# A change to a kernel

A Trainium2 kernel in Tile. Each change is traced through the code before it is run; then its result is given, and at the end why.

## The inputs

From the reference program:

~~~python
D_MODEL = 2048
BATCH = 1
SEQ = 256
DEPTH = 1
BRANCH_WIDTH = 1024
N_BRANCH = 3
GLA_HEADS = 4
GLA_DK = 128
GLA_DV = 256
GLA_RANK = 16
GLA_TAU = 16.0
GLA_CHUNK = 64
SWA_Q_HEADS = 16
SWA_KV_HEADS = 2
SWA_HEAD_DIM = 64
SWA_WINDOW = 128
MOBA_HEADS = 8
MOBA_HEAD_DIM = 128
MOBA_BLOCK = 256
MOBA_TOPK = 3
MOBA_Q_CHUNK = 16
DEEPNORM_ALPHA = (2 * DEPTH) ** 0.25
DEEPNORM_BETA = (8 * DEPTH) ** -0.25
LN_EPS = 1e-5
RMS_EPS = 1e-6
IN_SPLITS = (
    GLA_HEADS * GLA_DK, GLA_HEADS * GLA_DK, GLA_HEADS * GLA_DV, GLA_RANK, BRANCH_WIDTH,
    SWA_Q_HEADS * SWA_HEAD_DIM, SWA_KV_HEADS * SWA_HEAD_DIM, SWA_KV_HEADS * SWA_HEAD_DIM, BRANCH_WIDTH,
    MOBA_HEADS * MOBA_HEAD_DIM, MOBA_HEADS * MOBA_HEAD_DIM, MOBA_HEADS * MOBA_HEAD_DIM, BRANCH_WIDTH,
    N_BRANCH * D_MODEL,
)
VALUE_SEGMENTS = (2, 7, 11)
D_IN = sum(IN_SPLITS)
_first_inputs = first_inputs
_narrow_inputs = first_inputs
MIX_WIDTH = D_MODEL
CONV_CH = MIX_WIDTH // 2
CONV_GROUPS = 8
CHUNK = 64
def setup_inputs(seed=0):
    out = dict(first_inputs(seed))
    for name, value in second_inputs(seed + 1).items():
        if name != "x":
            out[name + "_2"] = value
    for name, value in third_inputs(seed + 2).items():
        if name != "x":
            out[name + "_3"] = value
    return out
def setup_inputs(seed=0):
    import zlib
    import numpy as np
    out = dict(_drawn_inputs(seed))
    spreads = {}
    factors = {'swa_sinks': 3.647, 'b_i_3': 6.288}
    for name, (base, spread) in spreads.items():
        noise = np.random.default_rng([zlib.crc32(name.encode()), seed]).standard_normal(out[name].shape)
        drawn = base * np.exp(spread * noise) if base else spread * noise
        out[name] = __import__('jax').numpy.asarray(drawn.astype(out[name].dtype))
    for name, factor in factors.items():
        out[name] = (out[name] * factor).astype(out[name].dtype)
    return out
~~~

## The kernel

This version passes the check below. Parts that the changes do not touch are left out, as marked.

~~~python
import math
from contextlib import ExitStack
import numpy as np
import concourse.bass as bass
import concourse.tile as tile
from concourse import mybir
F32 = mybir.dt.float32
F32R = mybir.dt.float32r
I32 = mybir.dt.int32
AF = mybir.ActivationFunctionType
ALU = mybir.AluOpType
AX = mybir.AxisListType
D = 2048
T = 256
KT = 16
# ... lines 16 to 18 left out
def _units(w):
    K, C = w.shape
    v = w.reshape(K // 256, 2, 128, C // 512, 512).transpose(3, 0, 2, 1, 4)
    return v.reshape(-1, 128, 1024)
def _units_n(w, n):
    K, C = w.shape
    kk = 1024 // n
    v = w.reshape(K // (128 * kk), kk, 128, n).transpose(0, 2, 1, 3)
    return v.reshape(-1, 128, 1024)
def _narrow(w, n=32):
    K, c = w.shape
    o = np.zeros((128, K // 128, n), np.float32)
    o[:, :, :c] = w.reshape(K // 128, 128, c).transpose(1, 0, 2)
    return o.reshape(128, -1)
# ... lines 33 to 38 left out
    return np.take(w, order, axis=axis).reshape(s)
def _constants():
    i = np.arange(128)
    f = []
    f.append(np.eye(128))
    tri = (i[:, None] <= i[None, :]).astype(np.float32)
    f.append(tri)
    f.append(tri / 16.0)
    cm = np.where(i[None, :] <= i[:, None], 0.0, NEG)
    up = np.where(i[None, :] > i[:, None], 0.0, NEG)
    f.append(np.concatenate([cm, np.zeros((128, 128)), cm], 1))
    f.append(np.concatenate([cm, up, cm], 1))
    f.append(np.concatenate([np.full((128, 1), 0.0), np.full((128, 1), -0.5),
                             np.full((128, 1), 1.0), np.zeros((128, 1)),
                             np.ones((128, 128)), np.full((128, 128), 1.0 / 1024)], 1))
    cf = np.concatenate(f, 1).astype(np.float32)
    m = []
    for hs in LEVELS:
        seg = i // (2 * hs)
        first = (i % (2 * hs)) < hs
        m.append((seg[:, None] == seg[None, :]) & first[:, None] & ~first[None, :])
    m.append(np.eye(128, dtype=bool))
    return cf, np.concatenate(m, 1).astype(np.int32)
ORDER2 = (("c", 0), ("c", 1), ("q", 0), ("q", 1), ("z", 0), ("z", 1))
NARROW2 = 8 * sum({"c": 2, "q": 3, "z": 1}[kind] for kind, c in ORDER2[:ORDER2.index(("q", 0)) + 1])
# ... lines 64 to 72 left out
CF, CI = _constants()
CF_IDENT, CF_TRI, CF_TRIG, CF_CAUS, CF_SWA, CF_MISC = 0, 128, 256, 384, 768, 1152
def pack(inp):
# ... lines 76 to 78 left out
    a["x_t"] = np.ascontiguousarray(x.reshape(T, KT, 128).transpose(2, 1, 0)).reshape(128, KT * T)
    a["x"] = x.reshape(2, 128, D)
    a["cf"] = CF
# ... lines 82 to 87 left out
    u = [_units(aq), _units(ak), _units(av), _units(_pair_heads(bq, 1)),
         _units_n(np.concatenate([bk, bv], 1), 256),
         _units(cq), _units(ck), _units(cv), _units(ag), _units(_pair_heads(bg, 1)), _units(cg)]
    for m in range(4):
        for n in range(3):
            u.append(_units(mg[:, n * D + m * 512: n * D + m * 512 + 512]))
            u.append(_units(wb[n][:, m * 512:(m + 1) * 512]))
# ... lines 95 to 102 stand in the diff
                              _cols(g["ln_g"][0]), _cols(g["ln_b"][0])], 1)
    a["sinks"] = g["swa_sinks"]
    a["ln_r"] = np.concatenate([g["ln_g"], g["ln_b"]], 0)
    w = g["w_in_2"][0]
    cval, cgate, qw, kw, vw, zw = [w[:, i * 1024:(i + 1) * 1024] for i in range(6)]
    of = {"c": (cgate, cval), "q": (qw, kw, vw), "z": (zw,)}
    u = [_units(m[:, c * 512:c * 512 + 512]) for kind, c in ORDER2 for m in of[kind]]
    wo = g["w_out_2"][0]
    u += [_units(wo[:1024, :1536]), _units(wo[1024:, :1536]), _units(wo[:, 1536:])]
    wgu, wd = g["w_gate_up_2"][0], g["w_down_2"][0]
    for kind, f in _ffn_order(SUPER2):
        if kind == "up":
            u += [_units(wgu[:, f * 512:f * 512 + 512]), _units(wgu[:, 5632 + f * 512:5632 + f * 512 + 512])]
        else:
            u.append(_units(wd[SUPER2[f][0] * 512:(SUPER2[f][-1] + 1) * 512]))
    a["w2"] = np.concatenate(u, 0)
    a["w2n"] = _narrow(w[:, 6144:6160])
    dw = g["conv_dw_w_2"][0]
    gw = g["gdn_conv_w_2"][0]
    a["v2"] = np.concatenate([dw.reshape(31, 8, 128).transpose(2, 1, 0).reshape(128, 248),
                              gw.reshape(4, 24, 128).transpose(2, 1, 0).reshape(128, 96),
                              _cols(g["conv_dw_b_2"][0]), _cols(g["conv_ln_g_2"][0]), _cols(g["conv_ln_b_2"][0]),
                              _cols(g["gdn_norm_w_2"][0]), _cols(g["ln1_g_2"][0]), _cols(g["ln1_b_2"][0]),
                              _cols(g["ln2_g_2"][0]), _cols(g["ln2_b_2"][0])], 1)
    a["gdn_s"] = np.concatenate([g["gdn_A_log_2"], g["gdn_dt_bias_2"]], 1)
    a["ln1_r_2"] = np.concatenate([g["ln1_g_2"], g["ln1_b_2"]], 0)
    a["ln2_r_2"] = np.concatenate([g["ln2_g_2"], g["ln2_b_2"]], 0)
# ... lines 130 to 136 stand in the diff
    u += [_units(wo[:1536, :1536]), _units(wo[1536:, :1536]), _units(wo[:, 1536:])]
    wu, wd = g["w_up_3"][0], g["w_down_3"][0]
    for kind, f in _ffn_order(SUPER3):
        if kind == "up":
            u.append(_units(wu[:, f * 512:f * 512 + 512]))
# ... lines 142 to 148 stand in the diff
    a["bif"] = np.concatenate([g["b_i_3"], g["b_f_3"]], 1)
    a["lam"] = np.concatenate([g["lam_q1_3"], g["lam_k1_3"], g["lam_q2_3"], g["lam_k2_3"]], 1)
    i = np.arange(128, dtype=np.float32)
    d = i[:, None] - i[None, :]
    a["dist"] = np.concatenate([d, d + 128, d], 1)
    a["ln1_r_3"] = np.concatenate([g["ln1_g_3"], g["ln1_b_3"]], 0)
    a["ln2_r_3"] = np.concatenate([g["ln2_g_3"], g["ln2_b_3"]], 0)
# ... lines 156 to 179 left out
class Event(Side):
    def __init__(self):
        super().__init__(None, 0.0)
    def set(self, at):
        self.done, self.ready = True, at
FUNC_SET = {AF.Exp: 0, AF.Ln: 1, AF.Sigmoid: 2, AF.Silu: 3, AF.Sqrt: 4}
class Builder:
    RAW, HL, AHEAD, WINDOW = 5, 4, 3, 4
# ... lines 188 to 194 stand in the diff
    NSPLIT = (1, 1, 2, 2, 2, 2, 2, 2, 2)
    HOP, LAG, FILL, BANKS = 0.3, 3.0, 2.0, 4
    def __init__(self, ctx, tc, ap):
        self.tc, self.ap = tc, ap
        self.nc = Engines(self, tc.nc)
        self.clk = {"P": 0.0, "V": 0.0, "A": 0.0, "G": 0.0}
# ... lines 201 to 212 left out
        self.units, self.i_dma, self.i_split, self.i_use = [], 0, 0, 0
        self.live, self.hl, self.used = {}, {}, {}
    def account(self, key, op, a, k):
        out = a[0] if a else k["out"]
        n = out.free_size()
        ins = [x for x in list(a[1:]) + [k.get("in_"), k.get("in0"), k.get("in1"), k.get("in_values")] if isinstance(x, bass.AP)]
# ... lines 219 to 229 left out
        elif key == "A":
            c = (0.05 if psum else 0.093) + 0.000834 * n + 0.09 * sum(isinstance(k.get(i), bass.AP) for i in ("bias", "scale"))
            if k.get("accum_out") is not None:
                c += 0.093
            fn = FUNC_SET.get(a[2]) if op == "activation" else None
# ... lines 235 to 242 left out
        else:
            c = 0.1 + 0.0022 * n + (0.4 if k.get("op") == ALU.pow else 0.0)
# ... lines 245 to 251 left out
        self.clk[key] = max(self.clk[key], ready) + c
        if s is not None:
            s.ready = self.clk[key] + self.HOP
    def can(self, s):
        e, now = s.next, self.clk["P"]
# ... lines 257 to 259 left out
        if e == "F":
            return max(s.ready if s.key != "V" else 0.0, self.clk["V"]) <= now + self.FILL
        if e == "*":
            return s.ready <= now + 0.3 and min(self.clk["A"], self.clk["V"]) <= min(now + lag, self.hold)
        return (s.ready <= now + 0.3 or s.key == e) and self.clk[e] <= min(now + lag, self.hold)
    def free_bank(self):
        return sum(s.holds for s in self.urgent + self.sides) < self.BANKS
    def advance(self, s):
        self.pick = "V" if s.next in ("V", "F") or (s.next == "*" and self.clk["V"] < self.clk["A"]) else "A"
        self.cur, before = s, self.cur
# ... lines 270 to 296 left out
    def tick(self):
        while True:
            moved = False
            for s in self.active():
                self.start(s)
                if not s.done and not s.blocked() and s.next is not None and self.can(s):
                    self.advance(s)
                    moved = True
            self.sweep()
            if not moved:
                return
    def wait(self, *sides):
        while not all(s.done for s in sides):
            self.tick()
# ... lines 311 to 316 left out
            best = min(act, key=lambda s: max(s.ready, self.clk["P" if s.next == "P" else "A" if s.next in "A*" else
                                                                 "G" if s.next == "G" else "V"]))
            if best.next == "P":
                self.clk["P"] = max(self.clk["P"], best.ready)
            self.advance(best)
            self.sweep()
    def _add(self, q, gen):
        s = Side(gen, self.clk["P"] + self.HOP)
# ... lines 325 to 332 left out
    def copy(self, out, in_, scale=None):
        if self.pick == "V":
            if scale is None:
                self.nc.vector.tensor_copy(out, in_)
            else:
                self.nc.vector.tensor_scalar(out, in_, scale, None, op0=ALU.mult)
        elif scale is None:
            self.nc.scalar.copy(out, in_)
        else:
            self.nc.scalar.activation(out, in_, AF.Copy, scale=scale)
# ... lines 343 to 351 left out
    def const(self, shape, dt=F32, tag=None):
        n = self.name("cst")
        return self.pc.tile(shape, dt, name=n, tag=tag or n)
    def bank(self):
        return self.pm.tile([128, 512], F32, name=self.name("mb"), tag="mb")
# ... lines 357 to 359 left out
    def prefetch(self, upto):
        while self.i_dma < upto:
            src, n = self.units[self.i_dma]
# ... lines 363 to 366 left out
    def get(self, more=True):
        u = self.i_use
        self.i_use += 1
        if more:
            self.ahead(u, u + self.AHEAD + 1)
        hi, lo, at = self.hl.pop(u)
        self.clk["P"] = max(self.clk["P"], at)
        return hi, lo, u
    def ahead(self, u, upto):
        nc, N = self.nc, len(self.units)
        self.prefetch(min(N, self.i_split + self.RAW))
        while self.i_split < min(N, upto) and not (
                self.slow and self.i_split > u or self.press and self.urgent and self.i_split > u + self.NEAR):
            t, n = self.live.pop(self.i_split)
# ... lines 381 to 389 stand in the diff
        self.base = 0.0
    def done_with(self, u):
        self.used[u] = self.clk["P"]
    def gemm_b(self, x, evict, nk=KT, cols=512, k0=0):
# ... lines 394 to 402 stand in the diff
            hi, lo, u = self.get()
            for kk in range(per):
                xh, xl = x(k0 + k)
                i = 0
# ... lines 407 to 414 stand in the diff
                            self.tick()
# ... lines 416 to 421 stand in the diff
        self.base = 0.0
        self.tick()
    def gemm_a(self, x, evict, nk=KT, k0=0, tail=0):
        banks = [[self.bank()], [self.bank() for _ in range(2 if tail else 1)]]
        n = nk // 2
        def part(i, hl, kk, tb, half=None):
            k = 2 * i + kk
            xh, xl = x(k0 + k)
            ts = slice(tb * 128, tb * 128 + 128)
            w = 512 // len(banks[tb])
            for j in range(len(banks[tb])) if half is None else (half,):
                c = kk * 512 + j * w
                for t, (xt, wt) in enumerate(((xh, hl[0]), (xh, hl[1]), (xl, hl[0]))):
                    self.nc.tensor.matmul(banks[tb][j][:, 0:w], xt[:, ts], wt[:, c:c + w], start=(k == 0 and t == 0),
                                          stop=(k == nk - 1 and t == 2), skip_group_check=True)
                self.tick()
        for i in range(n - tail):
            hl = self.get()
# ... lines 440 to 442 left out
            self.done_with(hl[2])
        if tail:
            u = self.i_use
            self.ahead(u + tail, u + tail)
            hls = [self.get(more=False) for i in range(tail)]
# ... lines 448 to 450 left out
            self.hold = self.clk["P"] + tail * 6 * 0.215 - self.HOLD
            self.evict(evict, banks[0][0], 0)
            last = self.LAST
            for i in range(tail):
                for kk in range(2):
                    part(n - tail + i, hls[i], kk, 1, None if i < tail - last else 0)
                if i < tail - last:
                    self.done_with(hls[i][2])
                    if i < tail - self.LATE:
                        self.ahead(hls[i][2] + self.HL, hls[i][2] + self.HL + 1)
            self.evict(evict, banks[1][0], 1, 0)
            for i in range(tail - last, tail):
                for kk in range(2):
                    part(n - tail + i, hls[i], kk, 1, 1)
                self.done_with(hls[i][2])
            self.hold = math.inf
            self.evict(evict, banks[1][1], 1, 256)
        else:
            self.evict(evict, banks[0][0], 0)
            self.evict(evict, banks[1][0], 1)
    def split_pages(self, n):
        return [(self.page([128, 4, 256], F32R), self.page([128, 4, 256], F32R)) for _ in range(n)]
# ... lines 473 to 475 left out
    def split(self, hi, lo, src):
        self.nc.scalar.copy(hi, src)
        self.nc.vector.tensor_tensor(lo, src, hi, op=ALU.subtract)
    class Norm:
        def __init__(self, B, h):
            self.B, self.h = B, h
            self.st = B.const([128, 2, 8, 6], tag="st")
            self.mv, self.rs, self.nm = B.small([128, 2, 2]), B.small([128, 2]), B.small([128, 2])
            self.mean, self.scale = [Event(), Event()], [Event(), Event()]
        def load(self, rows):
            B = self.B
            self.gb = [[B.page([128, 1024]) for _ in range(2)] for _ in range(2)]
            for i in range(2):
                for hf in range(2):
                    B.nc.sync.dma_start(self.gb[i][hf],
                                        rows[i:i + 1, hf * 1024:hf * 1024 + 1024].to_broadcast([128, 1024]))
        def stats(self, s, i, tb, last):
# ... lines 493 to 495 left out
            if last:
                nc.vector.bn_aggr(self.mv[:, tb, :], self.st[:, tb, :, :])
                self.mean[tb].set(B.clk["V"])
                B.base = B.clk["V"]
                B.rsqrt(self.rs[:, tb:tb + 1], self.mv[:, tb, 1:2], 1.0, 1e-5)
                self.scale[tb].set(B.clk["G"] + B.HOP)
# ... lines 502 to 504 left out
        def apply(self, tb, c0, n):
            nc = self.B.nc
            i, s = c0 // 1024, slice(c0 % 1024, c0 % 1024 + n)
# ... lines 508 to 510 left out
            nc.vector.scalar_tensor_tensor(z, z, self.mv[:, tb, 0:1], g, op0=ALU.subtract, op1=ALU.mult)
# ... lines 512 to 527 left out
    def ln_split(self, ln, gcol, bcol):
        nc, h = self.nc, ln.h
        pages = self.split_pages(4)
        of, first, sides = [None] * KT, 0, []
        moved = [Event(), Event()]
        self.press = True
        def shift(tb):
# ... lines 535 to 537 left out
            moved[tb].set(self.cur.ready)
        def scaled(tb, k0, n):
            z = h[tb][k0 // 8][:, k0 % 8 * 128:(k0 % 8 + n) * 128]
            if tb and k0 < self.ZV:
                yield ln.scale[tb]
                yield "V"
                nc.vector.tensor_scalar(z, z, ln.mv[:, tb, 0:1], ln.rs[:, tb:tb + 1], op0=ALU.subtract, op1=ALU.mult)
# ... lines 545 to 548 left out
        def tiles(k0, n):
# ... lines 550 to 555 left out
            for j in range(n):
                for tb in range(2):
                    c = (k0 % 8 + j) * 128
                    nc.tensor.transpose(b[:, j * 256 + tb * 128: j * 256 + tb * 128 + 128],
                                        h[tb][i][:, c:c + 128], self.ident)
            hi, lo = pages[k0 // 4]
            f = self.page([128, n, 256])
            yield "A"
            for j in range(n):
                k = k0 + j
                nc.scalar.activation(hi[:, k % 4, :], b[:, j * 256:j * 256 + 256], AF.Identity, bias=bcol[:, k:k + 1],
# ... lines 567 to 572 left out
            q = slice(k0 % 4, k0 % 4 + n)
            nc.vector.tensor_tensor(lo[:, q, :], f, hi[:, q, :], op=ALU.subtract)
        zs = [[None] * KT, [None] * KT]
# ... lines 576 to 589 left out
        at = self.kt_of(pages)
        def x(k):
            if not of[k].done:
                self.wait(of[k])
            if k == KT - 1:
                self.press = False
            self.clk["P"] = max(self.clk["P"], of[k].ready)
            return at(k)
        return x, sides
    def ln_residual(self, h, rows, sides):
        nc = self.nc
        for half in range(2):
            gb = [self.page([128, 1024]) for _ in range(2)]
            for i in range(2):
                nc.sync.dma_start(gb[i], rows[i:i + 1, half * 1024:half * 1024 + 1024].to_broadcast([128, 1024]))
# ... lines 605 to 607 left out
            self.cur.ready, self.cur.key = max(self.cur.ready, self.clk["P"] + 8.0), None
            for tb in range(2):
                for q in range(2):
                    s = slice(q * 512, q * 512 + 512)
                    yield "F"
                    nc.vector.tensor_tensor(h[tb][half][:, s], h[tb][half][:, s], gb[0][:, s], op=ALU.mult)
# ... lines 614 to 623 stand in the diff
        return t
    def setup(self):
        cf = self.load("cf", list(CF.shape))
        ci = self.load("ci", list(CI.shape), I32)
        self.ident = cf[:, CF_IDENT:CF_IDENT + 128]
        self.tri = cf[:, CF_TRI:CF_TRI + 128]
        self.trig = cf[:, CF_TRIG:CF_TRIG + 128]
        self.m_caus = cf[:, CF_CAUS:CF_CAUS + 384]
        self.m_swa = cf[:, CF_SWA:CF_SWA + 384]
        self.mhalf = cf[:, CF_MISC + 1:CF_MISC + 2]
        self.ones = cf[:, CF_MISC + 4:CF_MISC + 132]
        self.mean1k = cf[:, CF_MISC + 132:CF_MISC + 260]
        self.lev = [ci[:, l * 128:l * 128 + 128] for l in range(8)]
    def load_x(self):
        pages = self.split_pages(4)
        f = [self.page([128, 4, 256]) for _ in range(4)]
        for c in range(4):
            self.nc.sync.dma_start(f[c], self.ap["x_t"][:, c * 1024:(c + 1) * 1024].rearrange("p (k t) -> p k t", t=256))
            if c == 0:
                self.prefetch(1)
        self.prefetch(3)
        at, done = self.kt_of(pages), [0]
        self.slow = True
        def x(k):
            while done[0] < min(8, k // 2 + 2):
                c, q = divmod(done[0], 2)
                s = slice(q * 2, q * 2 + 2)
                self.split(pages[c][0][:, s, :], pages[c][1][:, s, :], f[c][:, s, :])
                done[0] += 1
            if self.slow and done[0] == 8:
                self.slow = False
                self.ahead(self.i_use, self.i_use + 2)
            return at(k)
        return x
    def load_h(self):
        h = [[self.page([128, 1024]) for _ in range(2)] for _ in range(2)]
        for tb in range(2):
# ... lines 661 to 663 left out
    def soft_rows(self, S, bias, sink=None, norm=True, P=None):
# ... lines 665 to 669 left out
        for tb, q in enumerate((slice(0, 128), slice(128, 384))):
# ... lines 671 to 696 left out
    def transpose_p(self, P):
        b = self.side_bank()
        for i in range(3):
            self.nc.tensor.transpose(b[:, i * 128:i * 128 + 128], P[:, i * 128:i * 128 + 128], self.ident)
        return b
    def pv(self, o, v0, v1, PT):
        nc = self.nc
        nc.tensor.matmul(o, v0, PT[:, 0:256], start=True, stop=False, skip_group_check=True)
        nc.tensor.matmul(o[:, 128:256], v1, PT[:, 256:384], start=False, stop=True, skip_group_check=True)
    def turn(self, P):
# ... lines 707 to 709 left out
        self.copy(P, b[:, 0:384])
    def attention(self, qT, kT, v0, v1, bias, out):
# ... lines 712 to 716 left out
        yield "P"
        O = self.side_bank()
        self.pv(O[:, 0:256], v0, v1, P)
        yield "*"
        self.copy(out, O[:, 0:256])
# ... lines 722 to 728 stand in the diff
        ln_g, ln_b = v1[:, 50:66], v1[:, 66:82]
# ... lines 730 to 742 stand in the diff
                b = self.side_bank()
                nc.tensor.matmul(b, alrT[:, tb * 128:tb * 128 + 128], wup, start=True, stop=True)
                yield "V"
                l = g[:, tb, :]
                nc.vector.tensor_tensor(l, b, glab, op=ALU.add)
# ... lines 748 to 753 left out
                nc.vector.scalar_tensor_tensor(l, l, 0.0, e, op0=ALU.min, op1=ALU.subtract)
        s_pre = self.add(gla_pre())
        def copy_out(dst, scale):
            def ev(b):
                for i in range(2):
                    d = dst[:, 2 * i:2 * i + 2, :]
                    s = b[i].rearrange("p (a t) -> p a t", t=256)
                    if scale is None:
                        nc.scalar.copy(d, s)
# ... lines 763 to 765 left out
        def copy_v(dst, c):
            return lambda b, tb: nc.scalar.copy(dst[tb][:, c * 512:c * 512 + 512], b)
        self.gemm_b(x, copy_out(aq, 128 ** -0.5))
        self.gemm_b(x, copy_out(ak, None))
        for c in range(2):
            self.gemm_a(x, copy_v(av, c))
        def gla_head(h, out):
# ... lines 773 to 782 left out
            nc.scalar.copy(bT, b[:, 0:256])
            at = self.scr([128, 384])
            nc.gpsimd.memset(at[:, 0:256], 0.0)
            for l, hs in enumerate(LEVELS + (0,)):
                if hs:
# ... lines 788 to 791 left out
                    nc.vector.tensor_tensor(v(E), bv, bv[:, :, hs - 1:hs].to_broadcast([128, n, 2 * hs]),
                                            op=ALU.subtract)
# ... lines 794 to 804 left out
                for tb in range(2):
                    s = slice(tb * 128, tb * 128 + 128)
                    nc.tensor.matmul(b[:, s], lhs[:, s], rhs[:, s], start=True, stop=True)
                yield "V"
                nc.vector.copy_predicated(at[:, 0:256].rearrange("p (a t) -> p a t", t=128),
# ... lines 810 to 821 left out
            self.copy(at[:, 256:384], b[:, 0:128])
            yield "P"
            o = self.side_bank()
            vs = slice(h * 256, h * 256 + 256)
            nc.tensor.matmul(o[:, 0:256], at[:, 0:128], av[0][:, vs], start=True, stop=True)
            nc.tensor.matmul(o[:, 256:512], at[:, 256:384], av[0][:, vs], start=True, stop=False)
            nc.tensor.matmul(o[:, 256:512], at[:, 128:256], av[1][:, vs], start=False, stop=True)
# ... lines 829 to 840 left out
            for hf in range(2):
                for tb in range(2):
                    nc.tensor.transpose(b[:, hf * 256 + tb * 128:hf * 256 + tb * 128 + 128],
                                        ot[tb][:, hf * 128:hf * 128 + 128], self.ident)
            yield "*"
            for hf in range(2):
                self.copy(out[:, hf, :], b[:, hf * 256:hf * 256 + 256], norm_g[:, hf:hf + 1])
        ya = [self.page([128, 4, 256]) for _ in range(2)]
        s_gla = [self.add(gla_head(h, ya[h // 2][:, (h % 2) * 2:(h % 2) * 2 + 2, :])) for h in range(4)]
        bq = [self.page([128, 4, 256]) for _ in range(2)]
        bkv = self.page([128, 2, 256])
        bv = self.page([128, 2, 128])
        for c in range(2):
            self.gemm_b(x, copy_out(bq[c], 64 ** -0.5))
        def ev_kv(b):
            nc.scalar.copy(bkv, b[0].rearrange("p (a t) -> p a t", t=256))
        self.gemm_b(x, ev_kv, cols=256)
        def swa_v():
            yield "P"
            b = self.side_bank()
            for tb in range(2):
                nc.tensor.transpose(b[:, tb * 128:tb * 128 + 128], bkv[:, 1, tb * 128:tb * 128 + 128], self.ident)
            yield "*"
            self.copy(bv, b[:, 0:256].rearrange("p (a t) -> p a t", t=128))
        s_v = self.add(swa_v())
        def swa_pair(j, out):
            PT = []
            for r in range(2):
                rows = slice(r * 64, r * 64 + 64)
                yield "P"
                S = self.side_bank()
                self.qk(S, bq[j // 4][rows, j % 4, :], bkv[rows, 0, :])
# ... lines 873 to 879 left out
            for r in range(2):
                rows = slice(r * 64, r * 64 + 64)
                self.pv(O[rows, 0:256], bv[:, 0, rows], bv[:, 1, rows], PT[r])
            yield "*"
            self.copy(out, O[:, 0:256])
        yb = [self.page([128, 4, 256]) for _ in range(2)]
        s_swa = [self.add(swa_pair(j, yb[j // 4][:, j % 4, :])) for j in range(8)]
        cq = [self.page([128, 4, 256]) for _ in range(2)]
        ck = [self.page([128, 4, 256]) for _ in range(2)]
        cv = [self.page([128, 1024]) for _ in range(2)]
        for c in range(2):
            self.gemm_b(x, copy_out(cq[c], 128 ** -0.5))
        for c in range(2):
            self.gemm_b(x, copy_out(ck[c], None))
        for c in range(2):
            self.gemm_a(x, copy_v(cv, c))
        yc = [self.page([128, 4, 256]) for _ in range(2)]
        s_mob = []
        for h in range(8):
            vs = slice(h * 128, h * 128 + 128)
# ... lines 900 to 902 left out
        def ev_gate(raw, pages):
            def ev(b):
                hi, lo = pages
                s = self.page([128, 4, 256])
                for i in range(2):
                    q = slice(2 * i, 2 * i + 2)
                    nc.scalar.activation(s[:, q, :], b[i].rearrange("p (a t) -> p a t", t=256), AF.Silu)
                for i in range(2):
                    q = slice(2 * i, 2 * i + 2)
                    nc.vector.tensor_tensor(s[:, q, :], s[:, q, :], raw[:, q, :], op=ALU.mult)
                    self.split(hi[:, q, :], lo[:, q, :], s[:, q, :])
            return ev
        for raws, need in ((ya, s_gla), (yb, s_swa), (yc, s_mob)):
            for c in range(2):
# ... lines 917 to 921 left out
                self.gemm_b(x, ev)
# ... lines 923 to 925 left out
        for m in range(4):
            acc = self.page([128, 4, 256])
            pages = self.split_pages(1)[0]
            for n in range(3):
                gate = self.page([128, 4, 256])
                def ev_m(b, n=n, m=m, gate=gate):
                    for cb in range(4):
                        c = n * 16 + m * 4 + cb
                        nc.scalar.activation(gate[:, cb, :], b[cb // 2][:, (cb % 2) * 256:(cb % 2) * 256 + 256],
                                             AF.Sigmoid, bias=b_merge[:, c:c + 1])
                self.gemm_b(x, ev_m)
                def ev_u(b, n=n, gate=gate, acc=acc, pages=pages):
                    for i in range(2):
                        q = slice(2 * i, 2 * i + 2)
# ... lines 940 to 947 left out
                self.gemm_b(y, ev_u, nk=8, k0=n * 8)
# ... lines 949 to 956 left out
    def copy_out(self, dst, scale):
        def ev(b):
            for i in range(2):
                d = dst[:, 2 * i:2 * i + 2, :]
                s = b[i].rearrange("p (a t) -> p a t", t=256)
                if scale is None:
                    self.nc.scalar.copy(d, s)
# ... lines 964 to 966 left out
    def conv4(self, dst, wcol, c0):
        nc = self.nc
        def gen(b):
            for t in range(4):
                yield "V" if t else "A"
                for cb in range(4):
                    p = b[cb // 2][:, (cb % 2) * 256:(cb % 2) * 256 + 256 - t]
                    w = wcol[:, (c0 + cb) * 4 + 3 - t:(c0 + cb) * 4 + 4 - t]
                    d = dst[:, cb, t:]
# ... lines 976 to 982 left out
    def ev_h(self, h, c, first, ln=None):
        nc = self.nc
        def ev(b, tb, c0=None):
            c1, w = c % 2 * 512 + (c0 or 0), 512 if c0 is None else 256
            s = h[tb][c // 2][:, c1:c1 + w]
# ... lines 988 to 996 left out
    def block2(self, h, x, res, store):
        nc, ap = self.nc, self.ap
        v2 = self.load("v2", list(ap["v2"].shape), tag="w")
# ... lines 1000 to 1005 left out
        gs = self.load("gdn_s", [128, 16], src=ap["gdn_s"].to_broadcast([128, 16]), tag="c3")
        ident, tri = self.ident, self.tri
        ch = [self.page([128, 4, 256]) for _ in range(2)]
        ca = [self.page([128, 4, 256]) for _ in range(2)]
# ... lines 1010 to 1023 left out
        def conv_norm(waits):
# ... lines 1025 to 1030 left out
            for k in range(8):
# ... lines 1032 to 1034 left out
                nc.vector.tensor_tensor(a, a, b[:, 0:256], op=ALU.subtract)
# ... lines 1036 to 1050 left out
            for c in range(2):
                for q in range(4):
# ... lines 1053 to 1058 left out
                    if q % 2:
                        s = slice(q - 1, q + 1)
                        nc.scalar.copy(cy[c][0][:, s, :], ca[c][:, s, :])
                        yield "V"
                        nc.vector.tensor_tensor(cy[c][1][:, s, :], ca[c][:, s, :], cy[c][0][:, s, :], op=ALU.subtract)
        s_conv = []
        def conv(c):
# ... lines 1066 to 1069 left out
            def ev_c(b):
                for i in range(2):
                    q = slice(2 * i, 2 * i + 2)
                    nc.vector.tensor_tensor(ch[c][:, q, :], ch[c][:, q, :],
                                            b[i].rearrange("p (a t) -> p a t", t=256), op=ALU.mult)
            self.gemm_b(x, ev_g)
            self.gemm_b(x, ev_c)
            s_conv.append(self.add_fill(taps(c)))
            if len(s_conv) == 2:
# ... lines 1079 to 1091 stand in the diff
            a, e, na = self.small([128, 2, 8]), self.small([128, 2, 8]), self.small([128, 8])
            nc.scalar.activation(na, gs[:, 0:8], AF.Exp)
            yield "V"
            nc.vector.tensor_tensor(a, bt[:, :, 8:16], gs[:, 8:16].unsqueeze(1).to_broadcast([128, 2, 8]), op=ALU.add)
            yield "A"
# ... lines 1097 to 1105 left out
            for tb in range(2):
                nc.tensor.matmul(b[:, tb * 8:tb * 8 + 8], tri, a[:, tb, :], start=True, stop=True)
                nc.tensor.matmul(b[:, 16 + tb * 8:24 + tb * 8], self.ones, a[:, tb, :], start=True, stop=True)
            yield "A"
            nc.scalar.copy(gc, b[:, 0:16].rearrange("p (a c) -> p a c", c=8))
            nc.scalar.copy(gl, b[:, 16:32].rearrange("p (a c) -> p a c", c=8))
            nc.scalar.activation(eg, gc, AF.Exp)
            yield "V"
            nc.vector.tensor_tensor(kd, gl, gc, op=ALU.subtract)
            yield "A"
            nc.scalar.activation(kd, kd, AF.Exp)
        def norms(c, q, k, waits):
            for s in waits:
                yield s
            hs = slice(c * 4, c * 4 + 4)
            ss = self.const([128, 2, 2, 4], tag="c6")
# ... lines 1122 to 1128 left out
            for i in range(2):
                for tb in range(2):
                    for j in range(4):
                        nc.tensor.matmul(b[:, (i * 2 + tb) * 4 + j:(i * 2 + tb) * 4 + j + 1],
                                         sq[i][:, j, tb * 128:tb * 128 + 128], self.ones[:, 0:1], start=True, stop=True)
            yield "V"
            nc.vector.tensor_scalar(ss, b[:, 0:16].rearrange("p (i a c) -> p i a c", i=2, a=2), 1e-6, None, op0=ALU.add)
            rk = self.const([128, 2, 4], tag="c7")
# ... lines 1137 to 1142 left out
            nc.vector.scalar_tensor_tensor(rowv[:, :, hs], rowv[:, :, hs], -0.5, gc[:, :, hs], op0=ALU.mult,
                                           op1=ALU.subtract)
# ... lines 1145 to 1148 left out
        def head(hd, qT, kT, vT, out):
            tbs = [slice(0, 128), slice(128, 256)]
# ... lines 1151 to 1157 left out
            for tb in range(2):
                nc.tensor.matmul(b[:, tbs[tb]], cl(rowv, tb).to_broadcast([128, 128]), ident, start=True, stop=True)
            for tb in range(2):
                nc.tensor.transpose(b[:, 256 + tb * 128:384 + tb * 128], vT[:, tbs[tb]], ident)
# ... lines 1162 to 1178 left out
            nc.scalar.copy(two(U), ident.unsqueeze(1).to_broadcast([128, 2, 128]))
            yield "P"
            b = self.side_bank()
            for tb in range(2):
                nc.tensor.transpose(b[:, tbs[tb]], N[:, tbs[tb]], ident)
                nc.tensor.transpose(b[:, 256 + tb * 128:384 + tb * 128], E[:, tbs[tb]], ident)
# ... lines 1185 to 1188 left out
            nc.scalar.copy(AT, b[:, 256:512])
            for l in range(5, -1, -1):
                yield "P"
                b = self.side_bank()
                for tb in range(2):
                    nc.tensor.matmul(b[:, tbs[tb]], N[:, tbs[tb]], U[:, tbs[tb]], start=True, stop=True)
                    nc.tensor.transpose(b[:, 256 + tb * 128:384 + tb * 128], U[:, tbs[tb]], ident)
                yield "A"
                nc.scalar.copy(WX.rearrange("p a t -> p (a t)"), b)
# ... lines 1198 to 1201 left out
                if l < self.BLOCKS:
                    yield "A"
                    hs = LEVELS[l]
                    for r in range(0, 128, 2 * hs):
                        nc.scalar.copy(two(U)[r:r + hs, :, r + hs:r + 2 * hs],
# ... lines 1207 to 1213 left out
            nc.tensor.transpose(b[:, 128:256], kT[:, 0:128], ident)
            yield "A"
            nc.scalar.copy(vk[:, 0:128], b[:, 0:128])
# ... lines 1217 to 1223 left out
            nc.scalar.copy(S1, b[:, 0:128])
            nc.scalar.copy(oo[:, 0:128], b[:, 128:256])
# ... lines 1226 to 1237 left out
            nc.scalar.copy(vn, b[:, 0:128])
# ... lines 1239 to 1258 left out
            for tb in range(2):
                nc.tensor.transpose(b[:, tbs[tb]], oo[:, tbs[tb]], ident)
            yield "A"
            nc.scalar.activation(out, b[:, 0:256], AF.Copy, scale=nw)
        yr = [self.page([128, 4, 256]) for _ in range(2)]
        s_head, s_g = [], []
        def qkv(c):
            qkv = [self.page([128, 4, 256]) for _ in range(3)]
            s_cv = []
            for i in range(3):
# ... lines 1269 to 1275 stand in the diff
                def hd(j=j):
                    yield s_n
                    yield from head(c * 4 + j, qkv[0][:, j, :], qkv[1][:, j, :], qkv[2][:, j, :], yr[c][:, j, :])
                s_head.append(self.add(hd()))
        zs = [self.page([128, 4, 256]) for _ in range(2)]
        def gate(c):
# ... lines 1282 to 1284 left out
            self.gemm_b(x, ev_z)
# ... lines 1286 to 1288 left out
        def gated(c, i):
# ... lines 1290 to 1292 left out
            q = slice(2 * i, 2 * i + 2)
            nc.vector.tensor_tensor(zs[c][:, q, :], zs[c][:, q, :], yr[c][:, q, :], op=ALU.mult)
            yield "A"
            nc.scalar.copy(gy[c][0][:, q, :], zs[c][:, q, :])
            yield "V"
            nc.vector.tensor_tensor(gy[c][1][:, q, :], zs[c][:, q, :], gy[c][0][:, q, :], op=ALU.subtract)
# ... lines 1299 to 1302 left out
        for c in range(3):
            self.gemm_a(self.kt_of(cy), self.ev_h(h, c, True), nk=8)
        self.wait(*s_gy)
        ln = self.Norm(self, h)
        for c in range(3):
            self.gemm_a(self.kt_of(gy), self.ev_h(h, c, False, ln), nk=8)
# ... lines 1309 to 1316 left out
        def act_up(g_, pages):
            def ev(b):
                for i in range(2):
                    q = slice(2 * i, 2 * i + 2)
# ... lines 1321 to 1323 left out
        def up(f):
            g_ = self.page([128, 4, 256])
            pages = self.split_pages(1)[0]
            self.gemm_b(x2, act_gate(g_))
            self.gemm_b(x2, act_up(g_, pages))
            return pages
        def end(ln):
            if store:
                ln.load(ap["ln2_r_2"])
# ... lines 1333 to 1336 left out
    def ffn(self, sup, up, h, res, end):
        ln = self.Norm(self, h)
        hid = {}
        for kind, f in _ffn_order(sup):
# ... lines 1341 to 1343 left out
            else:
# ... lines 1345 to 1348 left out
                for c in range(4):
                    if last and c == 3:
                        x = end(ln)
                    self.gemm_a(self.kt_of(pages), self.ev_h(h, c, f == 0, ln if last else None), nk=4 * len(pages),
                                tail=self.last(c) if last else 0)
        return x
    def block3(self, h, x, res):
        nc, ap = self.nc, self.ap
        v3 = self.load("v3", list(ap["v3"].shape), tag="v")
# ... lines 1358 to 1363 left out
        bif = self.load("bif", [128, 12], src=ap["bif"].to_broadcast([128, 12]), tag="c3")
        lamv = self.load("lam", [128, 256], src=ap["lam"].to_broadcast([128, 256]), tag="c1")
        dist = self.load("dist", [128, 384], tag="c2")
        ident = self.ident
        seg = (slice(0, 128), slice(128, 384))
        tbs = (slice(0, 128), slice(128, 256))
        ys = self.split_pages
        y = [None] * 4
        def ykt(k):
            if y[k // 4] is None:
                y[k // 4] = ys(1)[0]
            return y[k // 4][0][:, k % 4, :], y[k // 4][1][:, k % 4, :]
# ... lines 1376 to 1386 stand in the diff
            for tb in range(2):
                nc.tensor.transpose(b[:, tb * 32:tb * 32 + 32], nT[:, tbs[tb]], ident[0:32, 0:32])
            yield "A"
            nc.scalar.copy(nt, b[:, 0:64].rearrange("p (a c) -> p a c", c=32))
# ... lines 1391 to 1396 stand in the diff
                yield "P"
                S = self.side_bank()
                self.qk(S, qi[rows, hd // 2, :], ki[rows, :])
                yield "A"
                r = self.scr([128, 384])
# ... lines 1402 to 1409 left out
            for _ in range(8):
# ... lines 1411 to 1417 left out
            nc.vector.tensor_scalar(sel, idx, -2e38, 1.0, op0=ALU.is_le, op1=ALU.subtract)
            nc.vector.scalar_tensor_tensor(sel, sel, -NEG, self.m_caus, op0=ALU.mult, op1=ALU.add)
        s_idx = self.add(index())
        F_ = self.const([128, 2, 6])
        rr = self.const([128, 2, 6])
        def mgates():
# ... lines 1424 to 1434 left out
            nc.vector.scalar_tensor_tensor(a, a, 0.0, e, op0=ALU.min, op1=ALU.subtract)
# ... lines 1436 to 1439 left out
            nc.tensor.matmul(b[:, 6:12], self.ones, a[:, 0, :], start=False, stop=True)
            yield "A"
            nc.scalar.copy(F_, b[:, 0:12].rearrange("p (a c) -> p a c", c=6))
            yield "V"
            nc.vector.tensor_tensor(rr, li, F_, op=ALU.subtract)
# ... lines 1445 to 1490 left out
        vp = [self.page([128, 2, 512]) for _ in range(3)]
# ... lines 1492 to 1494 left out
        def copy_vp(c):
            return lambda b, tb: nc.scalar.copy(vp[c][:, tb, :], b)
        qkm = [self.page([128, 4, 256]) for _ in range(3)]
        s_cv = []
        for c in range(3):
            gen = self.conv4(qkm[c], mw, c * 4)
            self.gemm_b(x, lambda b, gen=gen: s_cv.append(self.add_urgent(gen(b))))
        for c in range(3):
            self.gemm_a(x, copy_vp(c))
        mr = [self.page([128, 4, 256]) for _ in range(2)]
        def mhead(hd):
# ... lines 1506 to 1511 left out
            for tb in range(2):
                nc.tensor.matmul(b[:, 128 + tb * 128:256 + tb * 128], rr[:, tb, hd:hd + 1].to_broadcast([128, 128]), ident,
# ... lines 1514 to 1531 left out
            nc.vector.tensor_tensor(sm[:, 4, :], sm[:, 4, :], F_[:, :, hd], op=ALU.subtract)
# ... lines 1533 to 1546 left out
            for tb in range(2):
                nc.tensor.transpose(b[:, tbs[tb]], on[:, tbs[tb]], ident)
            yield "*"
            self.copy(mr[hd // 4][:, hd % 4, :], b[:, 0:256], mg[:, hd:hd + 1])
        s_m = [self.add(mhead(i)) for i in range(6)]
        qka = [self.page([128, 4, 256]) for _ in range(3)]
        def ev_qk(c):
            def ev(b):
                for i in range(2):
# ... lines 1556 to 1558 left out
                    else:
                        nc.scalar.copy(d, s)
            return ev
        for c in range(3):
            self.gemm_b(x, ev_qk(c))
# ... lines 1564 to 1610 left out
        def chead(hd):
            slope = 2.0 ** (-8.0 * (hd + 1) / 4)
            Ps = []
            for m in range(2):
                rows = slice(m * 64, m * 64 + 64)
# ... lines 1616 to 1645 left out
        def ev_o(c):
            def ev(b):
                self.wait(*s_m)
                for i in range(len(b)):
# ... lines 1650 to 1653 left out
                    for j in range(2):
                        hi, lo = ykt(6 + k + j)
# ... lines 1656 to 1658 left out
        self.gemm_b(x, ev_o(1), cols=256)
# ... lines 1660 to 1723 left out
~~~

## The check

Each version is built for the chip and then run in the instruction-level simulator with its race detector on. The run must end, and the outputs must be finite and agree with the reference within bounds. A version can fail by a data race, a semaphore race, a deadlock, NaN or inf, wrong values, a read of memory that it has not written, or a refusal by the build. The simulator fills memory that was never written with NaN and refuses most reads of bytes that still belong to an earlier tile. Tile gives a tile its slot at its first write; tiles of one tag take their slots in the order in which the code first writes them, while other ready work may be reordered; a deadlock over slots is found when the kernel is built.

## Change 1, to the kernel above

~~~diff
--- before.py
+++ after.py
@@ -95,8 +95,8 @@
     u.append(_units(g["w_o"][0]))
     a["w1"] = np.concatenate(u, 0)
     a["w1n"] = _narrow(alr)
-    wu = np.zeros((32, 512), np.float32)
-    wu[:16] = g["gla_w_up"][0]
+    wu = np.zeros((64, 512), np.float32)
+    wu[:16] = wu[32:48] = g["gla_w_up"][0]
     a["gla_w"] = wu
     a["gla_b"] = g["gla_b"]
     a["v1"] = np.concatenate([_cols(g["gla_norm_g"][0]), _cols(g["b_merge"][0].reshape(-1)),
@@ -130,7 +130,7 @@
     w = g["w_in_3"][0]
     sp = np.cumsum([0, 768, 768, 768, 512, 64, 8, 768, 768, 768, 768, 6, 6, 512, 512, 512])
     (qa, ka, va, qi, ki, wi, qm, km, vm, om, im, fm, qc, kc, vc) = [w[:, sp[i]:sp[i + 1]] for i in range(15)]
-    u = [_units(qi), _units_n(np.concatenate([ki, ki], 1), 128), _units(np.concatenate([qm, km], 1)),
+    u = [_units(qi), _units_n(np.concatenate([wi, im, fm, np.zeros((D, 44), np.float32), ki], 1), 128), _units(np.concatenate([qm, km], 1)),
          _units(np.concatenate([va, vm], 1)), _units(np.concatenate([qa, ka], 1)), _units(qc), _units(kc), _units(vc),
          _units(om[:, :512]), _units_n(om[:, 512:], 256)]
     wo = g["w_out_3"][0]
@@ -142,7 +142,6 @@
         else:
             u.append(_units(wd[SUPER3[f][0] * 512:(SUPER3[f][-1] + 1) * 512]))
     a["w3"] = np.concatenate(u, 0)
-    a["w3n"] = _narrow(np.concatenate([wi, im, fm], 1))
     a["v3"] = np.concatenate([g["conv_m_3"][0].reshape(4, 12, 128).transpose(2, 1, 0).reshape(128, 48),
                               _cols(g["m_norm_g_3"][0]), _cols(g["c_norm_g_3"][0]),
                               _cols(g["ln1_g_3"][0]), _cols(g["ln1_b_3"][0])], 1)
@@ -188,7 +187,7 @@
     LAST = 1
     PLAG, BLOCKS = 1.0, 3
     LATE, NEAR = 2, 1
-    ZV, HOLD = 4, 0.5
+    ZV, HOLD = 8, 0.5
     Z0 = ((0, 4), (4, 4), (8, 4), (12, 4))
     Z1 = ((0, 1), (1, 1), (2, 2), (4, 4), (8, 4), (12, 4))
     TAIL, PAGES, SCR = 4, 30, 8
@@ -381,9 +380,14 @@
             hi = self.phl.tile([128, 1024], F32R, name=self.name("hi"), tag="hi")
             lo = self.phl.tile([128, 1024], F32R, name=self.name("lo"), tag="lo")
             self.base = self.used.pop(self.i_split - self.HL, 0.0)
-            nc.scalar.copy(hi[:, :n], t[:, :n])
+            if n == 1024:
+                h, l, s = hi, lo, t
+            else:
+                v = hi.rearrange("p (k c) -> p k c", c=64)
+                h, l, s = v[:, :, 0:32], v[:, :, 32:64], t[:, :n].rearrange("p (k c) -> p k c", c=32)
+            nc.scalar.copy(h, s)
             self.base = max(self.base, self.clk["A"])
-            nc.vector.tensor_tensor(lo[:, :n], t[:, :n], hi[:, :n], op=ALU.subtract)
+            nc.vector.tensor_tensor(l, s, h, op=ALU.subtract)
             self.hl[self.i_split] = (hi, lo, self.clk["V"] + self.HOP)
             self.i_split += 1
             self.prefetch(min(N, self.i_split + self.RAW))
@@ -394,9 +398,7 @@
         nc = self.nc
         nb = (cols + 255) // 256
         banks = [self.bank() for _ in range(nb)]
-        per = 1024 // max(cols, 32) if cols != 32 else nk
-        nblk = max(1, cols // 128)
-        M = min(cols, 128)
+        per, nblk = 1024 // cols, cols // 128
         k = 0
         while k < nk:
             x(k0 + k)
@@ -407,8 +409,8 @@
                 for t, (wt, xt) in enumerate(((hi, xh), (lo, xh), (hi, xl))):
                     for cb in range(nblk):
                         c = kk * cols + cb * 128
-                        o = banks[cb // 2][:M, (cb % 2) * 256:(cb % 2) * 256 + 256]
-                        nc.tensor.matmul(o, wt[:, c:c + M], xt, start=(k == 0 and t == 0 and cb % 2 == 0),
+                        o = banks[cb // 2][:, (cb % 2) * 256:(cb % 2) * 256 + 256]
+                        nc.tensor.matmul(o, wt[:, c:c + 128], xt, start=(k == 0 and t == 0 and cb % 2 == 0),
                                          stop=(k == nk - 1 and t == 2), skip_group_check=True)
                         i += 1
                         if i % 3 == 0 or i == 3 * nblk:
@@ -416,6 +418,20 @@
                 k += 1
             self.done_with(u)
         self.evict(evict, banks)
+    def gemm_n(self, x, evict):
+        bank = self.bank()
+        x(0)
+        w, _, u = self.get()
+        for k in range(KT):
+            xh, xl = x(k)
+            c = k * 64
+            self.nc.tensor.matmul(bank[0:64, 0:256], w[:, c:c + 64], xh, start=(k == 0), stop=(k == KT - 1),
+                                  skip_group_check=True)
+            self.nc.tensor.matmul(bank[0:32, 0:256], w[:, c:c + 32], xl, start=False, stop=(k == KT - 1),
+                                  skip_group_check=True)
+            self.tick()
+        self.done_with(u)
+        self.evict(evict, bank)
     def evict(self, ev, *banks):
         self.base = self.clk["P"] + self.HOP
         ev(*banks)
@@ -614,10 +630,11 @@
                     yield "F"
                     nc.vector.tensor_tensor(h[tb][half][:, s], h[tb][half][:, s], gb[1][:, s], op=ALU.add)
     def plan(self, b):
-        w, n = self.ap[f"w{b}"], (self.ap[f"w{b}n"], 512)
+        w = self.ap[f"w{b}"]
         u = [(w[i], 1024) for i in range(w.shape[0])]
-        at = {1: 0, 2: NARROW2, 3: 10}[b]
-        self.units += u[:at] + [n] + u[at:]
+        if b < 3:
+            u.insert((0, NARROW2)[b - 1], (self.ap[f"w{b}n"], 512))
+        self.units += u
     def load(self, name, shape, dt=F32, src=None, tag=None):
         t = self.const(shape, dt, tag)
         self.nc.sync.dma_start(t, self.ap[name] if src is None else src)
@@ -722,7 +739,7 @@
     def block1(self):
         nc, ap = self.nc, self.ap
         x = self.load_x()
-        wup = self.load("gla_w", [32, 512], tag="c1")
+        wup = self.load("gla_w", [64, 512], tag="c1")
         self.setup()
         v1 = self.load("v1", list(ap["v1"].shape), tag="v")
         norm_g, b_merge = v1[:, 0:2], v1[:, 2:50]
@@ -730,13 +747,13 @@
         glab = self.load("gla_b", [128, 512], src=ap["gla_b"].to_broadcast([128, 512]), tag="c2")
         sink = self.load("sinks", [128, 16], src=ap["sinks"].to_broadcast([128, 16]), tag="c3")
         self.prefetch(self.RAW)
-        alrT = self.const([32, 256], tag="c4")
+        alrT = self.const([64, 256], tag="c4")
         g = self.page([128, 2, 512])
         aq, ak = self.page([128, 4, 256]), self.page([128, 4, 256])
         av = [self.page([128, 1024]) for _ in range(2)]
         def ev_alr(b):
-            nc.scalar.copy(alrT, b[0][0:32, 0:256])
-        self.gemm_b(x, ev_alr, cols=32)
+            nc.scalar.copy(alrT, b[0:64, 0:256])
+        self.gemm_n(x, ev_alr)
         def gla_pre():
             for tb in range(2):
                 yield "P"
@@ -1079,13 +1096,16 @@
                 s_conv.append(self.add_urgent(conv_norm(s_conv[:2])))
         col = self.const([128, 8, 2, 8], tag="c5")
         beta, gc, rowv, nbr, nbre, kd, eg, sc = [col[:, i] for i in range(8)]
-        baT = self.const([32, 256], tag="c4")
+        baT = self.const([64, 256], tag="c4")
         gl = self.const([128, 2, 8])
         def gates():
             yield "P"
             b = self.side_bank()
             for tb in range(2):
-                nc.tensor.transpose(b[:, tb * 32:tb * 32 + 32], baT[:, tb * 128:tb * 128 + 128], ident[0:32, 0:32])
+                for r in (0, 32):
+                    rows = slice(r, r + 32)
+                    nc.tensor.matmul(b[:, tb * 32:tb * 32 + 32], baT[rows, tb * 128:tb * 128 + 128], ident[rows, rows],
+                                     start=(r == 0), stop=(r == 32))
             yield "A"
             bt = b[:, 0:64].rearrange("p (a c) -> p a c", c=32)
             nc.scalar.activation(beta, bt[:, :, 0:8], AF.Sigmoid)
@@ -1269,7 +1289,7 @@
                 gen = self.conv4(qkv[i], gw, i * 8 + c * 4)
                 self.gemm_b(x, lambda b, gen=gen: s_cv.append(self.add_urgent(gen(b))))
             if c == 0:
-                self.gemm_b(x, lambda b: nc.scalar.copy(baT, b[0][0:32, 0:256]), cols=32)
+                self.gemm_n(x, lambda b: nc.scalar.copy(baT, b[0:64, 0:256]))
                 s_g.append(self.add_urgent(gates()))
             s_n = self.add_urgent(norms(c, qkv[0], qkv[1], s_cv + s_g))
             for j in range(4):
@@ -1376,11 +1396,16 @@
         qi = self.page([128, 4, 256])
         kd = self.page([128, 512])
         ki, nT = kd[:, 0:256], kd[0:32, 256:512]
+        k_there = Event()
         nt = self.const([128, 2, 32], tag="c5")
         sel = self.const([128, 384], tag="c4")
         self.gemm_b(x, self.copy_out(qi, None))
-        self.gemm_b(x, lambda b: nc.scalar.copy(ki, b[0][:, 0:256]), cols=128)
-        self.gemm_b(x, lambda b: nc.scalar.copy(nT, b[0][0:32, 0:256]), cols=32)
+        def ev_k(b):
+            nc.scalar.copy(ki[64:128, :], b[0][64:128, 0:256])
+            nc.scalar.copy(nT, b[0][0:32, 0:256])
+            nc.scalar.dma_start(ki[0:64, :], ki[64:128, :])
+            k_there.set(self.clk["A"] + 4.0)
+        self.gemm_b(x, ev_k, cols=128)
         def narrow():
             yield "P"
             b = self.side_bank()
@@ -1391,6 +1416,7 @@
         s_nt = self.add_urgent(narrow())
         def index():
             yield s_nt
+            yield k_there
             idx = self.const([128, 384])
             for hd in range(8):
                 rows = slice((hd % 2) * 64, (hd % 2) * 64 + 64)
~~~

### Trace

1. Hunks in order.
- `gla_w`: [32,512] becomes [64,512]; rows 0:16 and 32:48 hold `gla_w_up`.
- `w3` second group: columns `wi, im, fm`, 44 zeros, `ki` (128 in all) replace `ki, ki`.
- `w3n` dropped.
- `ZV` 4 to 8: more `scaled` calls on VectorE.
- `ahead`: for n=512, hi and lo parts are interleaved in the `hi` tile, 32+32 columns per k; tags `hi`, `lo`.
- `gemm_b`: narrow case removed.
- `gemm_n`: new; one `mb` bank, outputs [0:64] and [0:32].
- `plan`: no narrow unit in block 3.
- `wup`, `alrT`: 64 partitions; tags c1, c4.
- `baT` [64,256]; in `gates` two transposes become four matmuls into one side bank.
- `qkv`: `gemm_n` fills `baT`.
- `block3`: `ev_k` with two copies, an SBUF-to-SBUF DMA, event `k_there`.
- `index` yields `k_there`.

2. `ahead`, n=512. `_narrow` gives 16 k-tiles × 32 columns = 512, so `s` is [128,16,32]. `v` is [128,16,64] over 1024 columns. k=0: h at 0:32, l at 32:64; k=7: 448:480, 480:512; k=15: 960:992, 992:1024. All of `hi` is written. The subtract reads `h` and writes `l` in the same tile, disjoint columns, both inputs from partition 0; Tile tracks the read after ScalarE's write by tile history. For n=1024 the operands equal the old full slices.

3. The `lo` tile for n=512 is declared and never written or read: `gemm_n` discards it with `w, _, u`. Does the `lo` ring lose step? A slot is given at the first write, so this tile takes none, and later `lo` tiles find slots earlier, not later. What the builder does with an untouched tile, the Trainium skill does not say; a refusal stays a small open chance.

4. `gemm_n` flags. k=0: first matmul `start=True` on partitions 0:64, so written-bits clear on quadrants 0 and 1 and are set on columns 0:256. The second, partitions 0:32, `start=False`, adds. k=7 and k=15 add in both. Rows 0:32 end as Whi·xh + Whi·xl, rows 32:64 as Wlo·xh: the three terms of the old loop. Both operands have 128 contraction partitions from partition 0, so one row tile. At k=15 both carry `stop`, with `skip_group_check=True`; the Trainium skill, "PSUM — Partial Sum Buffer", states that the last flag has no effect on the bits. The eviction reads [0:64, 0:256], all written.

5. `gla_pre`: `matmul(b, alrT[:, tb*128:...], wup, start=True, stop=True)` now contracts 64 partitions in one instruction. Rows 0:16 and 32:48 meet `gla_w_up`; the remaining rows are zero weights against zero padding from `_narrow`, finite. The sum restores alr·wup. Bytes per partition of c1 (2048) and c4 (1024 for `alrT`, `baT`) are unchanged.

6. `gemm_b`: callers now pass cols 512, 256, 128: per = 2, 4, 8; nblk = 4, 2, 1, as before. Both `cols=32` calls in blocks 1 and 2 move to `gemm_n`; the one in block 3 is deleted.

7. `plan`: b=1 inserts at 0, b=2 at `NARROW2`, as before. Block 3 formerly inserted at 10 = 8 `qi` units + 2 units of `_units_n(..., 128)` (2048/(128·8) = 2); the unit and its consumer go together. Whether lines 156 to 179 or 1660 to 1723 still name `w3n` is left out.

8. `ev_k`. Columns: 8+6+6 = 20, +44 = 64, +64 = 128. Bank rows 0:20 hold wi, im, fm, rows 20:64 zeros, rows 64:128 `ki`. `nT` = rows 0:32, the same content as the old narrow result. `ki[64:128]` is written by ScalarE with source and destination both at partition 64. `nc.scalar.dma_start(ki[0:64, :], ki[64:128, :])`: same dtype F32, SBUF to SBUF, legal from the ACT queue, disjoint partitions. Can the DMA read before the copy completes? Same-queue issue would not ensure it, but both access the tile `kd`, and Tile emits the wait from access history; `qk` is traced after `ev_k` and depends on the DMA likewise. `k_there` is set before `index` is added, so it only shifts the model clock. How the `Engines` wrapper and `account` treat `dma_start` on ScalarE is left out; `out.free_size()` and the "A" branch accept the positional operands.

9. `ZV`=8: for tb=1 and k0 in 0,1,2,4 the VectorE form (z − mean)·rs runs after `ln.scale[tb]`; k0=4 is new. The other branch, lines 545 to 548, is left out. The formula is the normalisation itself, over the same slice `z`, so values hold as printed.

10. `gates`, values. tb=0: r=0 writes `b[:, 0:32]` with `baT[0:32, 0:128]`ᵀ·`ident[0:32,0:32]`, start; r=32 adds `baT[32:64, 0:128]`ᵀ·`ident[32:64,32:64]`. tb=1: r=0 with start clears the bank's bits, data of columns 0:32 stays and that group is finished; columns 32:64 are written, then added. In program order the numbers are right, and both operands of each matmul share their start partition, 0 or 32, which is legal.

11. `gates`, concurrency. Each matmul contracts 32 partitions; the Trainium skill, "TensorE: Matmul & The Clock Gate", states that operands sliced at 32i:32i+32 land in distinct row groups and such matmuls run concurrently, starting a few ns apart. So r=0 is row tile (0,0) and r=32 is row tile (32,0). Both write `b[:, tb*32:tb*32+32]`: same bank, all four quadrants, the same 32 fp32 columns. Is there a wait between them? The four are traced back to back with no `yield`, no other engine in between; Tile gives two TensorE instructions queue order only, which does not suffice across row tiles of one tiling mode that write one bank and quadrant; a PSUM tile of its own for each is one cure. That page orders start and end by program order, not the overlap in between. The PSUM page adds that two TensorE writes from different row tiles of one tiling mode into one bank × quadrant raise the collision error at four or more columns. The old transposes all used rows 0:32, one row tile. Elsewhere `swa_pair` takes a new bank `S` per `rows`, and its `pv` varies only the output partitions. The pairs (tb0 r0, tb0 r32), (tb0 r32, tb1 r0) and (tb1 r0, tb1 r32) are unguarded: a bank conflict.

12. Weighing. Steps 2 to 10 close on printed lines, apart from the untouched `lo` tile and unseen wrapper code, which could stop the build but are not shown to. The conflict of step 11 is present on every schedule, reached in block 2 after the first `qkv`. The values would be right if the matmuls were taken strictly in order, so a pass is possible should the detector not treat row tiles; a builder check could also turn it into a refusal. The forecast is a data race, a PSUM bank conflict between row tiles in `gates`.

Verdict before the run: it fails with a data race (chance of passing: 27 in 100).

### Result

The version failed with a data race.

~~~text
PsumBankConflict: PSUM bank conflict (core 0): PE WRITE(sb1606_12636) and the earlier PE WRITE(sb1606_12636) both use PSUM bank 7, partitions 0-31, and nothing orders them: the earlier instruction is PE instruction #8776 and engine PE is only synchronized with PE instructions through #8772. PSUM collision: two Tensor Engine matmuls from different row tiles (stationary operands at SBUF partitions 0 and 32, tiling mode 32x128) write the same PSUM bank quadrant (partitions 0-127 and 0-127) without ordering. The PE array runs different row tiles of one tiling mode concurrently; on trn2 this is NRT error 1004 (PSUM_COLLISION) at 4 or more fp32 columns per matmul and silently wrong sums at 1-2 columns.
Prior Instruction I-12637 :  PE Matmult out=[dt.float32@sb1606_12636_set:[[512, 128], [1, 32]]] in=[dt.float32@cst17_105_set:[[1412, 32], [1, 32]], dt.float32@cst1378_10561_set:[[256, 32], [1, 128]]] start_tensor_calc=True stop_tensor_calc=False tile_size=(32, 128) tile_position=(0, 0) 
Current Instruction I-12638 :  PE Matmult out=[dt.float32@sb1606_12636_set:[[512, 128], [1, 32]]] in=[dt.float32@cst17_105_set+45216:[[1412, 32], [1, 32]], dt.float32@cst1378_10561_set+8192:[[256, 32], [1, 128]]] start_tensor_calc=False stop_tensor_calc=True tile_size=(32, 128) tile_position=(32, 0) 
~~~

## Trying a fix

Step 11 found this fault: the message's I-12637 and I-12638 are the `r=0` and `r=32` matmuls of `gates`, at tile positions (0, 0) and (32, 0), both writing `b` in bank 7. The repair puts all four matmuls on one row tile.

~~~diff
--- before.py
+++ after.py
@@ -1105,5 +1105,5 @@
                 for r in (0, 32):
                     rows = slice(r, r + 32)
-                    nc.tensor.matmul(b[:, tb * 32:tb * 32 + 32], baT[rows, tb * 128:tb * 128 + 128], ident[rows, rows],
+                    nc.tensor.matmul(b[:, tb * 32:tb * 32 + 32], baT[:, tb * 128:tb * 128 + 128], ident[0:64, rows],
                                      start=(r == 0), stop=(r == 32))
             yield "A"
~~~

All four matmuls now contract partitions 0:64, so queue order suffices. Column c of `ident[0:64, rows]` selects row r+c of `baT`, and the other 63 products are zero because `ev` fills all 64 rows with finite values. Accumulation still adds the two halves, and no space is added. The remaining risk is block 3, which the first fault may have hidden: the DMA in `ev_k` and its unseen wrapper. A pass is likely. Chance of passing: 83 in 100.

The patched version passed the check.

The pass confirms that the row-tile conflict is gone and that no further fault in the change stops the check; the patched version was not run on a chip. The patch cures the fault: both slices of `ident` still add in PSUM, now from one row tile.

## Why change 1 failed

The PSUM page that steps 4 and 11 cite gives the rule: TensorE writes from different row tiles must not reach one bank and quadrant at the same time, and software has to order them. Before the change both transposes read partitions 0:32, so they shared one row tile and queue order sufficed. A chip would be harmed too: at 32 columns that page gives error 1004.

The trace in hindsight. Step 11 decided it, and the first of its three pairs is the one reported. The failing run reached the simulator, so the build accepts the row-tile pair and the untouched `lo` tile of step 3, and the detector does treat row tiles, which settles the doubts of step 12. Steps 7, 8 and 9 rested on left-out lines (users of `w3n`, the ScalarE `dma_start` wrapper, the other branch of `scaled`); the patched version keeps those parts of the change and passes. The other two pairs were not reported, and the patch puts them on one row tile as well.

To carry over. When a change makes two TensorE instructions run on different row tiles, as slices of a contraction that start at partitions 0 and 32 do, check whether they write the same PSUM bank quadrant with nothing but queue order between them: on trn2 different row tiles of one tiling mode can run concurrently, and queue order does not separate them.
